# A change to a kernel

A Trainium2 kernel in Tile for eight cores. Each change is traced through the code before it is run; then its result is given, and at the end why.

## The inputs

From the reference program:

~~~python
D_MODEL = 2048
BATCH = 1
SEQ = 512
DEPTH = 1
HEAD_DIM = 128
N_Q_HEADS = 8
N_KV_HEADS = 2
Q_GROUP = N_Q_HEADS // N_KV_HEADS
ATTN_W = N_Q_HEADS * HEAD_DIM
KV_W = N_KV_HEADS * HEAD_DIM
Q_BLOCK = 128
ROPE_AXIS_DIM = HEAD_DIM // 2
ROPE_THETA = 10000.0
GRID_W = 64
CONV_W = D_MODEL // 2
CONV_K = 3
OFF_Q = 0
OFF_K = OFF_Q + ATTN_W
OFF_V = OFF_K + KV_W
OFF_CH = OFF_V + KV_W
OFF_CB = OFF_CH + CONV_W
OFF_CC = OFF_CB + CONV_W
OFF_GA = OFF_CC + CONV_W
OFF_GC = OFF_GA + D_MODEL
W_IN = OFF_GC + D_MODEL
PEER_HEADS = 8
PEER_N_KEYS = 128
PEER_N_EXPERTS = PEER_N_KEYS * PEER_N_KEYS
PEER_DK = 256
PEER_HALF = PEER_DK // 2
PEER_TOPK = 16
PEER_CHUNK = 128
PLE_DIM = 256
EPS = 1e-6
kernel_name = 'hybrid_gqa_shortconv_peer_encoder_block'
_drawn_inputs = setup_float32
def setup_float32(seed: int = 0) -> dict:
    key = jax.random.key(0)
    ks = jax.random.split(key, 20)
    f32 = jnp.float32
    nrm = lambda k, shape, s: jax.random.normal(k, shape, f32) * s
    gain = lambda k, shape: 1.0 + 0.05 * jax.random.normal(k, shape, f32)
    return {
        'x': nrm(ks[0], (BATCH, SEQ, D_MODEL), 1.0),
        'p': nrm(ks[1], (DEPTH, BATCH, SEQ, PLE_DIM), 1.0),
        'g_mix': gain(ks[2], (DEPTH, D_MODEL)),
        'w_in': nrm(ks[3], (DEPTH, D_MODEL, W_IN), D_MODEL ** -0.5),
        'g_q': gain(ks[4], (DEPTH, HEAD_DIM)),
        'g_k': gain(ks[5], (DEPTH, HEAD_DIM)),
        'conv_w': nrm(ks[6], (DEPTH, CONV_K, CONV_W), CONV_K ** -0.5),
        'w_attn_out': nrm(ks[7], (DEPTH, ATTN_W, D_MODEL), ATTN_W ** -0.5),
        'w_conv_out': nrm(ks[8], (DEPTH, CONV_W, D_MODEL), CONV_W ** -0.5),
        'w_out': nrm(ks[9], (DEPTH, D_MODEL, D_MODEL), D_MODEL ** -0.5),
        'g_ffn': gain(ks[10], (DEPTH, D_MODEL)),
        'w_peer_q': nrm(ks[11], (DEPTH, D_MODEL, PEER_HEADS * PEER_DK), D_MODEL ** -0.5),
        'peer_sub_keys': nrm(ks[12], (DEPTH, PEER_HEADS, 2, PEER_N_KEYS, PEER_HALF), PEER_HALF ** -0.5),
        'peer_u': nrm(ks[13], (DEPTH, PEER_N_EXPERTS, D_MODEL), D_MODEL ** -0.5),
        'peer_v': nrm(ks[14], (DEPTH, PEER_N_EXPERTS, D_MODEL), PEER_HEADS ** -0.5),
        'g_ple': gain(ks[15], (DEPTH, D_MODEL)),
        'w_ple': nrm(ks[16], (DEPTH, PLE_DIM, D_MODEL), PLE_DIM ** -0.5),
        'w_ple_gate': nrm(ks[17], (DEPTH, D_MODEL, D_MODEL), D_MODEL ** -0.5),
    }
def setup_float32(seed=0):
    import zlib
    import numpy as np
    out = dict(_drawn_inputs(seed))
    spreads = {}
    factors = {'g_q': 8.0, 'g_k': 7.56, 'g_ple': 6.606}
    for name, (base, spread) in spreads.items():
        noise = np.random.default_rng([zlib.crc32(name.encode()), seed]).standard_normal(out[name].shape)
        drawn = base * np.exp(spread * noise) if base else spread * noise
        out[name] = __import__('jax').numpy.asarray(drawn.astype(out[name].dtype))
    for name, factor in factors.items():
        out[name] = (out[name] * factor).astype(out[name].dtype)
    return out
def setup_inputs():
    return {k: jnp.asarray(v).astype(jnp.bfloat16) for k, v in setup_float32(0).items()}
~~~

## The kernel

This version passes the check below. Parts that the changes do not touch are left out, as marked.

~~~python
import contextlib
import numpy as np
import concourse.bass as bass
from concourse import mybir
from concourse.libnrt import PhysicalAddress
from concourse.replica_groups import get_dma_mask_from_physical, logical_to_physical_core_id
BF = mybir.dt.bfloat16
FP16 = mybir.dt.float16
F32 = mybir.dt.float32
U32 = mybir.dt.uint32
ALU = mybir.AluOpType
ACTF = mybir.ActivationFunctionType
AX = ("core_a", "core_b", "hbm")
GROUPS = [list(range(8))]
K = 1024
EPS = 1e-6
SEQ, D = 512, 2048
OFF_K, OFF_V, OFF_CH, OFF_CB, OFF_CC, OFF_GA, OFF_GC = 1024, 1280, 1536, 2560, 3584, 4608, 6656
def input_shard_spec():
    return {
        "p": (None, None, AX, None),
        "conv_w": (None, None, AX),
        "w_attn_out": (None, None, AX),
        "w_conv_out": (None, None, AX),
        "w_out": (None, AX, None),
        "w_peer_q": (None, None, AX),
        "peer_sub_keys": (None, AX, None, None, None),
        "peer_u": (None, AX, None),
        "peer_v": (None, AX, None),
    }
def _tables():
    inv = 10000.0 ** (-np.arange(0, 64, 2, dtype=np.float32) / 64.0)
    p = np.arange(128)
    row = np.stack([2 * i + p // 64 for i in range(4)], 1).astype(np.float32)
    ang = np.concatenate(
        [(row[:, :, None] * inv[None, None, :]).reshape(128, 128), (p % 64).astype(np.float32)[:, None] * inv[None, :]], 1
    )
    return np.concatenate([np.cos(ang), np.sin(ang)], axis=1).astype(np.float32)
def kernel(tc, ins, outs):
    nc = tc.nc
    out = outs[0]
    eye = np.concatenate([np.eye(128), np.tile(np.arange(128), (128, 1))], axis=1).astype(np.float16)
# ... lines 43 to 61 left out
    tok = nc.sync.snap(pid * 64)
    st = contextlib.ExitStack()
    with st:
        st.enter_context(tc.manual_schedule(engines={mybir.EngineType.PE, mybir.EngineType.SP}))
        mem = st.enter_context(tc.tile_pool(name="mem", bufs=1))
        psp = st.enter_context(tc.tile_pool(name="psp", bufs=8, space=bass.MemoryType.PSUM))
        def T(name, shape, dt, off):
            return mem.tile(shape, dt, name=name, offset=int(off))
        nps = [0]
        def P(dt=F32):
            nps[0] += 1
            n = 512 if dt == F32 else 1024
            return psp.tile([128, n], dt, name=f"ps{nps[0]}", tag="bank")
        B0 = 192 * K
# ... lines 76 to 79 left out
        iota = T("iota", [128, 128], FP16, B0 + 768)
        onesb = T("onesb", [128, 128], BF, B0 + 1024)
        identf2 = T("identf2", [128, 128], F32, B0 + 1536)
        gv = T("gv", [128, 64], F32, B0 + 2048)
# ... lines 84 to 87 left out
        epst = T("epst", [128, 1], F32, small + 800)
        nc.gpsimd.memset(epst[:], EPS)
        mhalf = T("mhalf", [128, 1], F32, small + 768)
        nc.gpsimd.memset(mhalf[:], -0.5)
        def rsqrt(dst, src, shape):
            nc.gpsimd.tensor_tensor(out=dst, in0=src, in1=mhalf[:].to_broadcast(shape), op=ALU.pow)
        gr = T("gr", [64, 128], BF, small)
        nc.vector.memset(gr[:], 0.0)
        warm = T("warm", [128, 1], F32, small + 928)
        nc.scalar.activation(out=warm[:], in_=epst[:], func=ACTF.Sqrt)
        xts = []
        for i in range(4):
# ... lines 100 to 109 left out
        def load_w(name, off, cols, base):
            t = T(name, [128, 16, cols], BF, base)
            nc.sync.dma_start(out=t[:], in_=w_in[:, :, bass.ds(off, cols)])
            return t
# ... lines 114 to 127 left out
        wcb = load_w("wcb", own + OFF_CB, 128, 20 * K)
        nc.vector.memset(onesb[:], 1.0)
        identh = c16[:, 0:128]
        nc.gpsimd.tensor_copy(identb[:], identh)
        nc.gpsimd.tensor_copy(iota[:], c16[:, 128:256])
        gps = P(BF)
        nc.tensor.transpose(gps[:, 0:64], gr[:], identb[0:64, 0:64])
        identh2 = T("identh", [128, 128], FP16, B0 + 256)
        nc.gpsimd.tensor_copy(identh2[:], identh)
        nc.gpsimd.tensor_copy(identf2[:], identh)
        nc.gpsimd.tensor_scalar(out=halfb[:], in0=identh, scalar1=0.5, scalar2=None, op0=ALU.mult)
        gqk = T("gqk", [128, 2, 128], F32, 99 * K)
        gqs = T("gqs", [128, 2, 128], F32, 100 * K)
        nc.gpsimd.tensor_copy(gqk[:], gqb[:])
        gh = gqk[:].rearrange("p n (a h j) -> p (n a) h j", a=2, h=2)
        gsh = gqs[:].rearrange("p n (a h j) -> p (n a) h j", a=2, h=2)
        nc.gpsimd.tensor_scalar(out=gsh[:, :, 0, :], in0=gh[:, :, 1, :], scalar1=-1.0, scalar2=None, op0=ALU.mult)
        nc.gpsimd.tensor_copy(gsh[:, :, 1, :], gh[:, :, 0, :])
        ra = T("ra", [128, 4, 128], F32, 104 * K)
        rb = T("rb", [128, 4, 128], F32, 106 * K)
# ... lines 148 to 151 left out
        ):
# ... lines 153 to 156 left out
            for h in range(2):
                nc.gpsimd.tensor_tensor(
                    out=d5[:, :, 0, h, :], in0=crow, in1=g5[:, 0, h, :].unsqueeze(1).to_broadcast([128, nt, 32]),
                    op=ALU.mult,
                )
                nc.gpsimd.tensor_tensor(
                    out=d5[:, :, 1, h, :], in0=ccol.unsqueeze(1).to_broadcast([128, nt, 32]),
                    in1=g5[:, 1, h, :].unsqueeze(1).to_broadcast([128, nt, 32]), op=ALU.mult,
                )
        ssq = T("ssq", [128, 4, 2], F32, small + 256)
# ... lines 167 to 169 left out
        def square(i):
            ca = 1152 if i == 3 else 1472
            nc.scalar.activation(out=xns[i][:, 0:ca], in_=xts[i][:, 0:ca], func=ACTF.Square, accum_out=ssq[:, i, 0:1])
            nc.vector.scalar_tensor_tensor(
                out=xns[i][:, ca:D], in0=xts[i][:, ca:D], scalar=1.0, in1=xts[i][:, ca:D], op0=ALU.mult, op1=ALU.mult,
                accum_out=ssq[:, i, 1:2],
            )
        def norm_stat(i):
            nc.vector.tensor_tensor(out=ssq[:, i, 0:1], in0=ssq[:, i, 0:1], in1=ssq[:, i, 1:2], op=ALU.add)
            nc.scalar.activation(
                out=ssq[:, i, 0:1], in_=ssq[:, i, 0:1], func=ACTF.Sqrt, scale=1.0 / D, bias=epst[:]
            )
        def norm_mult(i):
            nc.vector.reciprocal(rst[:, i : i + 1], ssq[:, i, 0:1])
            for cs in (slice(0, 1024), slice(1024, D)) if i == 3 else (slice(0, D),):
                nc.vector.tensor_scalar(
                    out=xns[i][:, cs], in0=xts[i][:, cs], scalar1=rst[:, i : i + 1], scalar2=None, op0=ALU.mult
                )
        def x_transposes(i):
            for dt in range(16):
                o = 256 * (dt % 4) + 128 * (i % 2)
                nc.tensor.transpose(
                    hps[4 * (i // 2) + dt // 4][:, o : o + 128], xns[i][:, 128 * dt : 128 * (dt + 1)], c16[:, 0:128]
                )
        hT = T("hT", [128, 16, 512], FP16, 144 * K)
        def h_evac(hf, on_act):
            for dt in range(16):
                o = 256 * (dt % 4)
                src = hps[4 * hf + dt // 4][:, o : o + 256]
                dst = hT[:, dt, 256 * hf : 256 * hf + 256]
                if dt in on_act:
                    nc.scalar.activation(out=dst, in_=src, func=ACTF.Copy, scale=gv[:, dt : dt + 1])
                else:
                    nc.vector.tensor_scalar(out=dst, in0=src, scalar1=gv[:, dt : dt + 1], scalar2=None, op0=ALU.mult)
        def zhalf(ps, w, c0, hf):
            for dt in range(16):
                nc.tensor.matmul(
                    ps[:, 256 * hf : 256 * hf + 256], lhsT=w[:, dt, c0 : c0 + 128],
                    rhs=hT[:, dt, 256 * hf : 256 * hf + 256], start=(hf == 0 and dt == 0), stop=(dt == 15),
                    skip_group_check=True,
                )
        square(0)
# ... lines 212 to 235 left out
        def zcol(w, c0=0):
            ps = P()
            for dt in range(16):
                nc.tensor.matmul(
                    ps[:], lhsT=w[:, dt, c0 : c0 + 128], rhs=hT[:, dt, :], start=(dt == 0), stop=(dt == 15)
                )
            return ps
        def gate_tanh(nm, pss, off):
            res = []
            for ct, ps in enumerate(pss):
                sg = T(f"sg{nm}{ct}", [128, 512], F32, off + 2 * K * ct)
                nc.scalar.activation(out=sg[:], in_=ps[:], func=ACTF.Tanh, scale=0.5)
                res.append(sg)
            return res
        def evac(i, dst, src):
            if i % 2 == 0:
                nc.scalar.copy(dst, src)
            else:
                nc.vector.tensor_copy(dst, src)
        u_in = ins["peer_u"][0].rearrange("(i j) d -> i j d", j=128)
        UN = [40, 44, 24, 28]
        un, uT = [], []
        def load_un(e):
            t = T(f"un{e}", [128, D], BF, UN[e] * K)
            nc.sync.dma_start(out=t[:], in_=u_in[e])
            un.append(t)
        def transpose_un():
            e = len(uT)
            ut = T(f"uT{e}", [128, 16, 128], BF, 64 * K + 4 * K * e)
            for hh in range(2):
                ps = P(BF)
                for j in range(8):
                    dt = 8 * hh + j
                    nc.tensor.transpose(ps[:, 128 * j : 128 * (j + 1)], un[e][:, 128 * dt : 128 * (dt + 1)], identb[:])
                evac(0 if e else hh, ut[:, 8 * hh : 8 * hh + 8, :].rearrange("p a b -> p (a b)"), ps[:])
            uT.append(ut)
        qq = T("qq", [128, 4, 128], FP16, 116 * K)
# ... lines 273 to 276 left out
        def norm_rope(ps, n, s0, sq, qn, t1, t2, a_tab, b_tab, dst):
            for k in range(n):
                nc.scalar.activation(
                    out=sq[:, k, :], in_=ps[:, 128 * k : 128 * k + 128], func=ACTF.Square,
                    accum_out=qst[:, s0 + k, 0:1],
                )
            nc.scalar.activation(
                out=qst[:, s0 : s0 + n, 0], in_=qst[:, s0 : s0 + n, 0], func=ACTF.Sqrt, scale=1.0 / 128.0, bias=epst[:]
            )
            nc.vector.reciprocal(qst[:, s0 : s0 + n, 1], qst[:, s0 : s0 + n, 0])
            for k in range(n):
                nc.vector.tensor_scalar(
                    out=qn[:, k, :], in0=ps[:, 128 * k : 128 * k + 128], scalar1=qst[:, s0 + k, 1:2], scalar2=None,
                    op0=ALU.mult,
                )
            nc.gpsimd.tensor_tensor(out=t1[:], in0=qn[:], in1=a_tab, op=ALU.mult)
            qnh = qn[:].rearrange("p n (a h j) -> p (n a) h j", a=2, h=2)
            t2h = t2[:].rearrange("p n (a h j) -> p (n a) h j", a=2, h=2)
            rbh = b_tab.rearrange("p n (a h j) -> p (n a) h j", a=2, h=2)
            for h in range(2):
                nc.vector.tensor_tensor(
                    out=t2h[:, :, h, :], in0=qnh[:, :, 1 - h, :], in1=rbh[:, :, h, :], op=ALU.mult
                )
            nc.vector.tensor_tensor(out=dst, in0=t1[:], in1=t2[:], op=ALU.add)
        kvp = P()
        for dt in range(16):
            nc.tensor.matmul(
                kvp[:, 0:256], lhsT=hT[:, dt, bass.ds(ptok, 128)], rhs=wkv[:, dt, :], start=(dt == 0), stop=(dt == 15)
            )
        nc.scalar.copy(kvs[:, 128:256], kvp[:, 128:256])
        norm_rope(
            kvp, 1, 4, T("ksq", [128, 1, 128], F32, 119 * K), T("kn", [128, 1, 128], F32, 119 * K + 512),
            T("kt1", [128, 1, 128], F32, 117 * K), T("kt2", [128, 1, 128], F32, 117 * K + 512), rka[:], rkb[:],
            kvs[:, 0:128].bitcast(FP16).unsqueeze(1),
        )
        with tc.collective(replica_groups=GROUPS, shared_outs=[kva[:]], sems=1) as cc:
            inc = cc.remote_dma_broadcast_einops(kva[:], kvs[:], remote_sem=cc.sems[0], repeat="R p f -> S p R f")
            cc.wait_inc(cc.sems[0], inc, acquire=[kva[:]])
        wgc = T("wgc", [128, 16, 256], BF, 32 * K)
        nc.gpsimd.tensor_copy(wgc[0:1, 0, 0:1], kvs[0:1, 0:1])
        nc.sync.dma_start(out=wgc[:], in_=w_in[:, :, bass.ds(own2 + OFF_GC, 256)])
        wao = T("wao", [128, 8, 256], BF, 56 * K)
# ... lines 319 to 329 left out
        for hh in range(2):
            ps = P()
            for k in range(2):
                i = 2 * hh + k
                for dt in range(16):
                    nc.tensor.matmul(
                        ps[:, 128 * k : 128 * k + 128], lhsT=hT[:, dt, 128 * i : 128 * (i + 1)], rhs=wq[:, dt, :],
                        start=(k == 0 and dt == 0), stop=(dt == 15), skip_group_check=True,
                    )
            norm_rope(
# ... lines 340 to 354 left out
        def softmax(i):
            sp = P()
            nc.tensor.matmul(sp[:], lhsT=qkT[:, 0, 128 * i : 128 * (i + 1)], rhs=qkT[:, 1, :], start=True, stop=True)
            mx = T(f"mx{i}", [128, 4], F32, small + 320 + 32 * i)
            nc.vector.tensor_reduce(out=mx[:, 0:1], in_=sp[:], axis=mybir.AxisListType.X, op=ALU.max)
            nc.vector.tensor_scalar(out=mx[:, 1:2], in0=mx[:, 0:1], scalar1=-scale, scalar2=None, op0=ALU.mult)
            pe = T(f"pe{i}", [128, 512], FP16, 108 * K + K * i)
            nc.scalar.activation(
                out=pe[:], in_=sp[:], func=ACTF.Exp, bias=mx[:, 1:2], scale=scale, accum_out=mx[:, 2:3]
            )
            nc.vector.reciprocal(mx[:, 3:4], mx[:, 2:3])
            nc.vector.tensor_scalar(out=pe[:], in0=pe[:], scalar1=mx[:, 3:4], scalar2=None, op0=ALU.mult)
            pes.append(pe)
        def p_transpose(i):
            tp = P(FP16)
            for s in range(4):
                nc.tensor.transpose(tp[:, 128 * s : 128 * (s + 1)], pes[i][:, 128 * s : 128 * (s + 1)], identh[:])
            pT = T(f"pT{i}", [128, 4, 128], FP16, 104 * K + K * i)
            nc.vector.tensor_copy(pT[:].rearrange("p a b -> p (a b)"), tp[:, 0:512])
            return pT
        def o_part(i, pT):
            ops = P()
            for s in range(4):
                nc.tensor.matmul(ops[:, 0:128], lhsT=kva[:, bass.ds(pslot[s], 1), 128:256].rearrange("p a f -> p (a f)"), rhs=pT[:, s, :], start=(s == 0), stop=(s == 3))
            nc.scalar.copy(oT[:, 128 * i : 128 * (i + 1)], ops[:, 0:128])
        nc.scalar.copy(chs[:], zcol(wch)[:])
        for n in range(2):
            tp = P(FP16)
            for i in range(4):
                src = (
                    qq[:, i, :]
                    if n == 0
                    else kva[:, bass.ds(pslot[i], 1), 0:128].rearrange("p a f -> p (a f)").bitcast(FP16)
                )
                nc.tensor.transpose(tp[:, 128 * i : 128 * (i + 1)], src, identh[:])
# ... lines 390 to 398 left out
        softmax(3)
        nc.vector.tensor_tensor(out=cu[:, 1:513], in0=ccp[:], in1=chs[:], op=ALU.mult)
        nc.gpsimd.tensor_scalar(out=acc[:], in0=cu[:, 0:512], scalar1=gv[:, 50:51], scalar2=None, op0=ALU.mult)
        cbp = P()
        pts = []
# ... lines 404 to 407 left out
        for sc_ in (1, 2):
            nc.vector.scalar_tensor_tensor(
                out=acc[:], in0=cu[:, sc_ : sc_ + 512], scalar=gv[:, 50 + sc_ : 51 + sc_], in1=acc[:],
                op0=ALU.mult, op1=ALU.add,
            )
        for i in range(4):
            o_part(i, pts[i])
        nc.vector.tensor_tensor(out=cvT[:], in0=cbp[:], in1=acc[:], op=ALU.mult)
        cva = T("cva", [128, 8, 512], BF, 136 * K)
        oa = T("oa", [128, 8, 512], BF, 128 * K)
        with tc.collective(replica_groups=GROUPS, shared_outs=[cva[:], oa[:]], sems=2) as cc:
            inc = cc.remote_dma_broadcast_einops(cva[:], cvT[:], remote_sem=cc.sems[0], repeat="R p f -> S p R f")
            cc.wait_inc(cc.sems[0], inc, acquire=[cva[:]])
            inc = cc.remote_dma_broadcast_einops(oa[:], oT[:], remote_sem=cc.sems[1], repeat="R p f -> S p R f")
            cc.wait_inc(cc.sems[1], inc, acquire=[oa[:]])
        sgc = gate_tanh("c", [zcol(wgc, 0), zcol(wgc, 128)], 124 * K)
        wpl = T("wpl", [128, 2, D], BF, 0)
        nc.gpsimd.tensor_copy(wpl[0:1, 0, 0:1], oT[0:1, 0:1])
        nc.sync.dma_start(out=wpl[:], in_=ins["w_ple"][0].rearrange("(k p) n -> p k n", p=128))
        po = T("po", [64, 256], BF, 8 * K)
        nc.sync.dma_start(out=po[:], in_=ins["p"][0, 0])
        NPE = 4
# ... lines 430 to 440 left out
        for ct in range(2):
# ... lines 442 to 447 left out
            nc.vector.scalar_tensor_tensor(
                out=t2[:], in0=sgc[ct][:], scalar=1.0, in1=yc[:], op0=ALU.add, op1=ALU.mult
            )
            mt2.append(t2)
        for ct in range(2):
# ... lines 453 to 458 left out
            nc.vector.scalar_tensor_tensor(
                out=t1[:], in0=sga[ct][:], scalar=1.0, in1=ya[:], op0=ALU.add, op1=ALU.mult
            )
            m = T(f"m{ct}", [128, 512], BF, 116 * K + K * ct)
            nc.vector.tensor_tensor(out=m[:], in0=t1[:], in1=mt2[ct][:], op=ALU.add)
            ms.append(m)
        transpose_un()
        WG = [(0, 4), (4, 4), (8, 4), (12, 2), (14, 2)]
        s2 = [T(f"s2_{g}", [128, 8, n, 64], BF, 144 * K + K * d0) for g, (d0, n) in enumerate(WG)]
        r2 = [T(f"r2_{g}", [128, 8, 64 * n], BF, 128 * K + K * d0) for g, (d0, n) in enumerate(WG)]
        x1g = T("x1g", [128, 16, 64], F32, 32 * K)
        sq1 = T("sq1", [128, 16, 64], BF, 36 * K)
        ple = T("ple", [128, 2, 512], F32, small + 2560)
        def ple_transposes():
            ptp = P(BF)
            for k in range(2):
                nc.tensor.transpose(ptp[:, 64 * k : 64 * (k + 1)], po[:, 128 * k : 128 * (k + 1)], identb[0:64, 0:64])
            pT2 = T("pT2", [128, 2, 64], BF, 8 * K + 512)
            nc.vector.tensor_copy(pT2[:].rearrange("p a b -> p (a b)"), ptp[:, 0:128])
            return pT2
        def ple_product(pT2, h):
            ps = P()
            for k in range(2):
                for q in range(4):
                    nc.tensor.matmul(
                        ps[32 * q : 32 * q + 32, :], lhsT=pT2[:, k, 32 * h : 32 * h + 32],
                        rhs=wpl[:, k, 512 * q : 512 * q + 512], start=(k == 0), stop=(k == 1), skip_group_check=True,
                    )
            nc.scalar.activation(out=ple[:, h, :], in_=ps[:], func=ACTF.Copy, scale=0.5)
        with tc.collective(replica_groups=GROUPS, shared_outs=[r[:] for r in r2], sems=len(WG)) as cc:
            for g, (d0, n) in enumerate(WG):
                for j in range(n):
                    dt = d0 + j
                    ps = P()
                    for ct in range(2):
# ... lines 494 to 497 left out
                inc = cc.remote_dma_broadcast_einops(
                    r2[g][:], s2[g][:].rearrange("p s a t -> p s (a t)"), remote_sem=cc.sems[g],
                    rearrange="R p S f -> S p R f",
                )
                cc.wait_inc(cc.sems[g], inc, acquire=[r2[g][:]])
            ssp = P()
            def x1_sum(g):
                d0, n = WG[g]
                w = 64 * n
                ps = P()
                for r in range(8):
                    nc.tensor.matmul(ps[:, 0:w], lhsT=halfb[:], rhs=r2[g][:, r, :], start=(r == 0), stop=False)
                nc.tensor.matmul(
                    ps[:, 0:w], lhsT=identb[:], rhs=xoT[:, d0 : d0 + n, :].rearrange("p a t -> p (a t)"),
                    start=False, stop=True,
                )
                gs = slice(d0, d0 + n)
                nc.scalar.activation(out=sq1[:, gs, :].rearrange("p a t -> p (a t)"), in_=ps[:, 0:w], func=ACTF.Square)
                nc.vector.tensor_tensor(
                    out=x1g[:, gs, :], in0=ps[:, 0:w].rearrange("p (a t) -> p a t", t=64),
                    in1=gv[:, 16 + d0 : 16 + d0 + n].unsqueeze(2).to_broadcast([128, n, 64]), op=ALU.mult,
                )
                nc.vector.tensor_copy(x1[:, gs, :].rearrange("p a t -> p (a t)"), ps[:, 0:w])
            def x1_squares(g):
                d0, n = WG[g]
                for dt in range(d0, d0 + n):
                    nc.tensor.matmul(ssp[:, 0:64], lhsT=onesb[:], rhs=sq1[:, dt, :], start=(dt == 0), stop=(dt == 15))
            pT2 = ple_transposes()
            x1_sum(0)
            nc.scalar.activation(out=warm[:], in_=sq1[:, 0, 0:1], func=ACTF.Sqrt)
            x1_sum(1)
            ple_product(pT2, 0)
# ... lines 530 to 538 left out
        rs1 = T("rs1", [128, 64], F32, small + 512)
        nc.scalar.activation(out=rs1[:], in_=ssp[:, 0:64], func=ACTF.Sqrt, scale=1.0 / D, bias=epst[:])
        nc.vector.reciprocal(rs1[:], rs1[:])
        h2o = T("h2o", [128, 16, 64], FP16, 54 * K)
        for k in range(4):
            ks = slice(4 * k, 4 * k + 4)
            nc.vector.tensor_tensor(
                out=h2o[:, ks, :], in0=x1g[:, ks, :], in1=rs1[:].unsqueeze(1).to_broadcast([128, 4, 64]), op=ALU.mult
            )
        h2 = [T(f"h2_{k}", [128, 8, 256], FP16, 144 * K + 4 * K * k) for k in range(4)]
        with tc.collective(replica_groups=GROUPS, shared_outs=[h[:] for h in h2], sems=4) as cc:
            for k in range(4):
                inc = cc.remote_dma_broadcast_einops(
                    h2[k][:], h2o[:, 4 * k : 4 * k + 4, :].rearrange("p a t -> p (a t)"), remote_sem=cc.sems[k],
                    repeat="R p f -> S p R f",
                )
                cc.wait_inc(cc.sems[k], inc, acquire=[h2[k][:]])
        while len(uT) < NPE:
            transpose_un()
        def h2k(dt):
            return h2[dt // 4][:, :, 64 * (dt % 4) : 64 * (dt % 4) + 64]
# ... lines 560 to 574 left out
        def u_tile():
            e = len(hid)
            hd = T(f"hid{e}", [128, 512], BF, 176 * K + K * e)
            ps = P()
            for dt in range(16):
                nc.tensor.matmul(ps[:], lhsT=uT[e][:, dt, :], rhs=h2k(dt), start=(dt == 0), stop=(dt == 15))
            nc.scalar.activation(out=hd[:], in_=ps[:], func=ACTF.Gelu)
            hid.append(hd)
        u_tile()
        sc = T("sc", [128, 4, 2, 128], F32, 160 * K)
        sc2 = T("sc2", [128, 4, 2, 128], F32, 164 * K)
        for i in range(4):
            ps = P()
            for a in range(2):
                nc.tensor.matmul(
                    ps[:, 128 * a : 128 * (a + 1)], lhsT=pqs[:, a, 128 * i : 128 * (i + 1)], rhs=keysT[:, a, :],
                    start=(a == 0), stop=True, skip_group_check=True,
                )
            nc.scalar.copy(sc[:, i, :, :].rearrange("p a b -> p (a b)"), ps[:, 0:256])
        for e in range(1, 4):
            u_tile()
        iota8 = T("iota8", [128, 128, 8], FP16, 76 * K)
        nc.gpsimd.tensor_copy(iota8[:], iota[:].unsqueeze(2).to_broadcast([128, 128, 8]))
        for e in range(4, 7):
            u_tile()
        NEG = -3.0e38
# ... lines 601 to 615 left out
        for i in range(4):
            nc.vector.tensor_tensor(
                out=cand[:, i, :].rearrange("p (a b) -> p a b", b=16),
                in0=sv[:, i, 0, :].unsqueeze(2).to_broadcast([128, 16, 16]),
                in1=sv[:, i, 1, :].unsqueeze(1).to_broadcast([128, 16, 16]), op=ALU.add,
            )
            nc.vector.max(tv[:, i, 0:8], cand[:, i, :])
            nc.vector.match_replace(cand2[:, i, :], tv[:, i, 0:8], cand[:, i, :], NEG)
            nc.vector.max(tv[:, i, 8:16], cand2[:, i, :])
            nc.vector.max_index(tp[:, i, 0:8], tv[:, i, 0:8], cand[:, i, :])
            nc.vector.max_index(tp[:, i, 8:16], tv[:, i, 8:16], cand2[:, i, :])
        pk = T("pk", [128, 4, 3, 16], FP16, 170 * K)
        tau = T("tau", [128, 2, 4, 16], U32, 170 * K + 512)
        taf = T("taf", [128, 2, 4, 16], F32, 171 * K)
        nc.vector.tensor_scalar(out=tau[:, 0], in0=tp[:], scalar1=4, scalar2=None, op0=ALU.logical_shift_right)
        nc.vector.tensor_scalar(out=tau[:, 1], in0=tp[:], scalar1=15, scalar2=None, op0=ALU.bitwise_and)
        nc.vector.tensor_copy(taf[:].rearrange("p a b c -> p (a b c)"), tau[:].rearrange("p a b c -> p (a b c)"))
        eq = T("eq", [128, 4, 16, 16], F32, 136 * K)
        for a in range(2):
            nc.vector.tensor_tensor(
                out=eq[:].rearrange("p a b c -> p (a b) c"),
                in0=taf[:, a].rearrange("p b c -> p (b c)").unsqueeze(2).to_broadcast([128, 64, 16]),
                in1=iota[:, 0:16].unsqueeze(1).to_broadcast([128, 64, 16]), op=ALU.is_equal,
            )
            nc.vector.tensor_tensor(
                out=eq[:], in0=eq[:], in1=sif[:, :, a, :].unsqueeze(2).to_broadcast([128, 4, 16, 16]), op=ALU.mult
            )
            with nc.allow_low_precision("integers below 128 are exact in fp16"):
                nc.vector.tensor_reduce(out=pk[:, :, a, :], in_=eq[:], axis=mybir.AxisListType.X, op=ALU.add)
        ex = T("ex", [128, 4, 16], F32, 171 * K + 512)
        es = T("es", [128, 8], F32, 171 * K + 768)
        nc.vector.tensor_tensor(
            out=ex[:], in0=tv[:], in1=tv[:, :, 0:1].to_broadcast([128, 4, 16]), op=ALU.subtract
        )
        nc.scalar.activation(out=ex[:], in_=ex[:], func=ACTF.Exp)
        nc.vector.tensor_reduce(out=es[:, 0:4], in_=ex[:], axis=mybir.AxisListType.X, op=ALU.add)
        nc.vector.reciprocal(es[:, 4:8], es[:, 0:4])
        nc.vector.tensor_tensor(
            out=pk[:, :, 2, :], in0=ex[:], in1=es[:, 4:8].unsqueeze(2).to_broadcast([128, 4, 16]), op=ALU.mult
        )
        kp = P(FP16)
        for i in range(4):
            nc.tensor.transpose(
                kp[0:48, 128 * i : 128 * (i + 1)], pk[:, i].rearrange("p a b -> p (a b)"), identh[:]
            )
        pkT = T("pkT", [48, 512], FP16, small + 1024)
        nc.vector.tensor_copy(pkT[:], kp[0:48, 0:512])
        dpool = st.enter_context(tc.tile_pool(name="dpk", bufs=1, space=bass.MemoryType.DRAM))
        pkd = dpool.tile([3, 8, 16, 64], FP16, name="pkd")
        it = T("it", [128, 3, 64], FP16, small + 2048)
        mark = T("mark", [1, 16], FP16, small + 960)
        nc.vector.tensor_copy(mark[:], pk[0:1, 0, 0, :])
        with tc.collective(replica_groups=GROUPS, shared_outs=[pkd[:], mark[:]], sems=1) as cc:
            inc = cc.remote_dma_broadcast_einops(
                pkd[:], pkT[:], remote_sem=cc.sems[0], rearrange="R (a k) (S t) -> S a R k t", sizes={"a": 3, "t": 64},
            )
            cc.wait_inc(cc.sems[0], inc, acquire=[pkd[:]])
        nc.sync.dma_start(out=it[:], in_=pkd[:].rearrange("a h k t -> (h k) a t"))
        v_in = ins["peer_v"][0].rearrange("(i j) d -> j i d", j=128)
        vt = []
        for b in range(4):
            t = T(f"v{b}", [128, 4, D], BF, 16 * K * b)
            if b == 0:
                nc.gpsimd.tensor_copy(t[0:1, 0, 0:1], it[0:1, 0, 0:1])
            nc.sync.dma_start(out=t[:], in_=v_in[:, 4 * b : 4 * b + 4, :])
            vt.append(t)
        gsn = T("gsn", [128, 128, 64], FP16, 128 * K)
        def g_chunk(c):
            b = c % 3
            ts = slice(8 * c, 8 * c + 8)
            p1 = T(f"p1_{c}", [128, 128, 8], FP16, 64 * K + 4 * K * b)
            p2 = T(f"p2_{c}", [128, 128, 8], FP16, 66 * K + 4 * K * b)
            nc.vector.tensor_tensor(
                out=p2[:], in0=iota8[:], in1=it[:, 1, ts].unsqueeze(1).to_broadcast([128, 128, 8]), op=ALU.is_equal
            )
            nc.vector.tensor_tensor(
                out=p1[:], in0=iota8[:], in1=it[:, 0, ts].unsqueeze(1).to_broadcast([128, 128, 8]), op=ALU.is_equal
            )
            nc.vector.tensor_tensor(
                out=p1[:], in0=p1[:], in1=it[:, 2, ts].unsqueeze(1).to_broadcast([128, 128, 8]), op=ALU.mult
            )
            for hh in range(2):
                ps = P()
                for q in range(4):
                    nc.tensor.matmul(
                        ps[:, 128 * q : 128 * (q + 1)], lhsT=p2[:, :, 4 * hh + q], rhs=p1[:, :, 4 * hh + q],
                        start=(q == 0), stop=True, skip_group_check=True,
                    )
                evac(0, gsn[:, :, 8 * c + 4 * hh : 8 * c + 4 * hh + 4], ps[:].rearrange("p (t i) -> p i t", i=128))
        c = 0
        for n in (0, 0, 1, 3, 3, 1):
            u_tile()
            for _ in range(n):
                g_chunk(c)
                c += 1
        gr5 = T("gr5", [128, 8, 16 * 64], FP16, 160 * K)
        with tc.collective(replica_groups=GROUPS, shared_outs=[gr5[:]], sems=1) as cc:
            inc = cc.remote_dma_broadcast_einops(
                gr5[:], gsn[:].rearrange("p (s i) t -> p s (i t)", s=8), remote_sem=cc.sems[0],
                rearrange="R p S f -> S p R f",
            )
            cc.wait_inc(cc.sems[0], inc, acquire=[gr5[:]])
        while len(hid) < 16:
            u_tile()
        for e in range(16):
            hv = hid[e][:].rearrange("p (r t) -> p r t", t=64)
            nc.vector.tensor_tensor(out=hv, in0=hv, in1=gr5[:, :, 64 * e : 64 * e + 64], op=ALU.mult)
        wg = []
        g_in = ins["w_ple_gate"][0].rearrange("(k p) n -> p k n", p=128)
        for b in range(4):
            t = T(f"wg{b}", [128, 4, D], BF, 64 * K + 16 * K * b)
            if b == 0:
                nc.gpsimd.tensor_copy(t[0:1, 0, 0:1], gr5[0:1, 0, 0:1])
            nc.sync.dma_start(out=t[:], in_=g_in[:, 4 * b : 4 * b + 4, :])
            wg.append(t)
        VG = [[(0, 4), (4, 4), (8, 4), (12, 4)], [(0, 4), (4, 4), (8, 4), (12, 2), (14, 2)]]
        s6 = [
            [T(f"s6_{h}_{g}", [128, 8, n, 32], BF, 128 * K + 2 * K * (g % 2)) for g, (d0, n) in enumerate(VG[h])]
            for h in range(2)
        ]
        r6 = [
            [T(f"r6_{h}_{g}", [128, 8, 32 * n], BF, 144 * K + 8 * K * h + 512 * d0) for g, (d0, n) in enumerate(VG[h])]
            for h in range(2)
        ]
        x2 = [T(f"x2_{h}", [128, 4, 4, 32], F32, 160 * K + 2 * K * h) for h in range(2)]
        x2g = [T(f"x2g_{h}", [128, 16, 32], BF, 164 * K + K * h) for h in range(2)]
        sq2 = [T(f"sq2_{h}", [128, 16, 4, 32], BF, 166 * K) for h in range(2)]
        xnf = [T(f"xnf_{h}", [128, 512], F32, 170 * K + 2 * K * h) for h in range(2)]
        rs2 = [T(f"rs2_{h}", [128, 1], F32, 174 * K + 32 * h) for h in range(2)]
        th = [T(f"th_{h}", [128, 512], F32, 136 * K + 4 * K * h) for h in range(2)]
        fin = [T(f"fin_{h}", [128, 512], BF, 138 * K + 4 * K * h) for h in range(2)]
        NC7 = [1, 2]
        fa = [
            [T(f"fa_{h}_{c}", [128, 8, 512 // NC7[h]], BF, 144 * K + 8 * K * h + 4 * K * c) for c in range(NC7[h])]
            for h in range(2)
        ]
        ov = out[0].rearrange("(r h t) (q f) -> h q t r f", r=8, h=2, q=4)
        ssn, lg = [None, None], [None, None]
        def v_group(cc, sem, h, g, e_outer=False):
            d0, n = VG[h][g]
            pss = [None] * n
            order = [(e, j) for e in range(16) for j in range(n)] if e_outer else [(e, j) for j in range(n) for e in range(16)]
            for e, j in order:
                if e == 0:
                    pss[j] = P()
                dt = d0 + j
                nc.tensor.matmul(
                    pss[j][:, 0:256], lhsT=vt[e // 4][:, e % 4, 128 * dt : 128 * (dt + 1)],
                    rhs=hid[e][:].rearrange("p (s t) -> p s t", t=64)[:, :, 32 * h : 32 * h + 32],
                    start=(e == 0), stop=(e == 15),
                )
                if e == 15:
                    evac(0, s6[h][g][:, :, j, :], pss[j][:, 0:256].rearrange("p (s t) -> p s t", t=32))
            inc = cc.remote_dma_broadcast_einops(
                r6[h][g][:], s6[h][g][:].rearrange("p s a t -> p s (a t)"), remote_sem=sem, rearrange="R p S f -> S p R f",
            )
            cc.wait_inc(sem, inc, acquire=[r6[h][g][:]])
        def x2_sum(h, g, on_pe):
            d0, n = VG[h][g]
            w = 32 * n
            x2p = x2[h][:, d0 % 4 : d0 % 4 + n, d0 // 4, :]
            if on_pe:
                ps = P()
                for r in range(8):
                    nc.tensor.matmul(ps[:, 0:w], lhsT=identb[:], rhs=r6[h][g][:, r, :], start=(r == 0), stop=(r == 7))
                tot = ps[:, 0:w]
            else:
                f4 = T(f"f4_{h}_{g}", [128, 4, w], F32, 132 * K)
                f2 = T(f"f2_{h}_{g}", [128, 2, w], F32, 134 * K)
                f1 = T(f"f1_{h}_{g}", [128, w], F32, 135 * K)
                nc.vector.tensor_tensor(out=f4[:], in0=r6[h][g][:, 0:4, :], in1=r6[h][g][:, 4:8, :], op=ALU.add)
                nc.vector.tensor_tensor(out=f2[:], in0=f4[:, 0:2, :], in1=f4[:, 2:4, :], op=ALU.add)
                nc.vector.tensor_tensor(out=f1[:], in0=f2[:, 0, :], in1=f2[:, 1, :], op=ALU.add)
                tot = f1[:]
            nc.vector.tensor_tensor(
                out=x2p, in0=tot.rearrange("p (a t) -> p a t", t=32), in1=x1[:, d0 : d0 + n, 32 * h : 32 * h + 32], op=ALU.add
            )
            nc.vector.tensor_tensor(
                out=x2g[h][:, d0 : d0 + n, :], in0=x2p,
                in1=gv[:, 32 + d0 : 32 + d0 + n].unsqueeze(2).to_broadcast([128, n, 32]), op=ALU.mult,
            )
            x2b = x2p.unsqueeze(2).to_broadcast([128, n, 4, 32])
            nc.vector.tensor_tensor(out=sq2[h][:, d0 : d0 + n], in0=x2b, in1=x2b, op=ALU.mult)
        def gate_logits(h, g):
            d0, n = VG[h][g]
            for dt in range(d0, d0 + n):
                nc.tensor.matmul(
                    ssn[h][:, 0:1], lhsT=sq2[h][:, dt].rearrange("p q t -> p (q t)"), rhs=onesb[:, 0:1],
                    start=(dt == 0), stop=(dt == 15),
                )
            for dt in range(d0, d0 + n):
                for q in range(4):
                    nc.tensor.matmul(
                        lg[h][32 * q : 32 * q + 32, :], lhsT=x2g[h][:, dt, :],
                        rhs=wg[dt // 4][:, dt % 4, 512 * q : 512 * q + 512], start=(dt == 0), stop=(dt == 15),
                        skip_group_check=True,
                    )
        def x2_transposes(h):
            xp = P()
            for k in range(4):
                nc.tensor.transpose(
                    xp[:, 128 * k : 128 * k + 128], x2[h][:, k].rearrange("p q t -> p (q t)"), identf2[:]
                )
            nc.scalar.copy(xnf[h][:], xp[:])
        def finish_half(h):
            nc.vector.tensor_scalar(
                out=rs2[h][:], in0=ssn[h][:, 0:1], scalar1=4.0 / D, scalar2=4.0 * EPS, op0=ALU.mult, op1=ALU.add
            )
            rsqrt(rs2[h][:], rs2[h][:], [128, 1])
            w = 512 // NC7[h]
            for c in range(NC7[h]):
                cs = slice(w * c, w * c + w)
                nc.scalar.activation(out=th[h][:, cs], in_=lg[h][:, cs], func=ACTF.Tanh, scale=rs2[h][:])
                nc.vector.scalar_tensor_tensor(
                    out=th[h][:, cs], in0=th[h][:, cs], scalar=1.0, in1=ple[:, h, cs], op0=ALU.add, op1=ALU.mult
                )
                nc.vector.tensor_tensor(out=fin[h][:, cs], in0=th[h][:, cs], in1=xnf[h][:, cs], op=ALU.add)
            with tc.collective(
                replica_groups=GROUPS, shared_outs=[f[:] for f in fa[h]], sems=NC7[h], stream="first half" if h == 0 else None
            ) as cc:
                for arm in tc.SwitchCoreId([mybir.EngineType.Pool], n=128):
                    rank = arm.logical % 8
                    chip = arm.logical - rank
                    phys = [logical_to_physical_core_id(chip + r) for r in range(8)]
                    dst = PhysicalAddress.from_phys(phys[0], node_id=arm.node_id_4)
                    masks = [get_dma_mask_from_physical(q, phys[0]) for q in phys]
                    for c in range(NC7[h]):
                        cc.remote_dma(
                            fa[h][c][:, rank, :], fin[h][:, w * c : w * c + w], remote_sem=cc.sems[c], pid=dst.pnc,
                            routing_id=dst.rid, dma_engine_mask=masks[rank],
                        )
                    if rank == 0:
                        for c in range(NC7[h]):
                            cc.wait_inc(cc.sems[c], sum(m.bit_count() for m in masks), acquire=[fa[h][c][:]])
        def store_half(h):
            w = 512 // NC7[h]
            with tc.If(pid == 0):
                for c in range(NC7[h]):
                    for q in range(4):
                        nc.sync.dma_start(
                            out=ov[h, q][:, :, w * c : w * c + w], in_=fa[h][c][32 * q : 32 * q + 32, :, :]
                        )
        def e6(h, gs):
            return tc.collective(replica_groups=GROUPS, shared_outs=[r6[h][g][:] for g in gs], sems=len(gs))
        with e6(0, range(4)) as cc:
            for g in range(4):
                v_group(cc, cc.sems[g], 0, g, g == 0)
                if g >= 1:
                    x2_sum(0, g - 1, False)
        with e6(1, (0, 1)) as cc:
            v_group(cc, cc.sems[0], 1, 0)
            x2_sum(0, 3, False)
            ssn[0], lg[0] = P(), P()
            for g in range(3):
                gate_logits(0, g)
            v_group(cc, cc.sems[1], 1, 1)
            gate_logits(0, 3)
            x2_transposes(0)
        finish_half(0)
        with e6(1, (2, 3, 4)) as cc:
            x2_sum(1, 0, False)
            v_group(cc, cc.sems[0], 1, 2)
            ssn[1], lg[1] = P(), P()
            gate_logits(1, 0)
            x2_sum(1, 1, False)
            store_half(0)
            v_group(cc, cc.sems[1], 1, 3)
            x2_sum(1, 2, False)
            gate_logits(1, 1)
            v_group(cc, cc.sems[2], 1, 4)
            gate_logits(1, 2)
            x2_sum(1, 3, True)
            gate_logits(1, 3)
            x2_sum(1, 4, True)
            x2_transposes(1)
            gate_logits(1, 4)
        finish_half(1)
        store_half(1)
~~~

## The check

Each version is built for the chip and then run in the instruction-level simulator with its race detector on. The run must end, and the outputs must be finite and agree with the reference within bounds. A version can fail by a data race, a semaphore race, a deadlock, NaN or inf, wrong values, a read of memory that it has not written, or a refusal by the build. The simulator fills memory that was never written with NaN and refuses most reads of bytes that still belong to an earlier tile. Tile gives a tile its slot at its first write; tiles of one tag take their slots in the order in which the code first writes them, while other ready work may be reordered; a deadlock over slots is found when the kernel is built.

## Change 1, to the kernel above

~~~diff
--- before.py
+++ after.py
@@ -751,6 +751,8 @@
         ]
         ov = out[0].rearrange("(r h t) (q f) -> h q t r f", r=8, h=2, q=4)
         ssn, lg = [None, None], [None, None]
+        c4d = T("c4d", [128, 1], BF, 174 * K + 96)
+        nc.gpsimd.memset(c4d[:], 4.0 / D)
         def v_group(cc, sem, h, g, e_outer=False):
             d0, n = VG[h][g]
             pss = [None] * n
@@ -795,13 +797,20 @@
                 in1=gv[:, 32 + d0 : 32 + d0 + n].unsqueeze(2).to_broadcast([128, n, 32]), op=ALU.mult,
             )
             x2b = x2p.unsqueeze(2).to_broadcast([128, n, 4, 32])
-            nc.vector.tensor_tensor(out=sq2[h][:, d0 : d0 + n], in0=x2b, in1=x2b, op=ALU.mult)
+            if on_pe:
+                nc.scalar.activation(out=sq2[h][:, d0 : d0 + n], in_=x2b, func=ACTF.Square)
+            else:
+                nc.vector.tensor_tensor(out=sq2[h][:, d0 : d0 + n], in0=x2b, in1=x2b, op=ALU.mult)
         def gate_logits(h, g):
             d0, n = VG[h][g]
             for dt in range(d0, d0 + n):
                 nc.tensor.matmul(
-                    ssn[h][:, 0:1], lhsT=sq2[h][:, dt].rearrange("p q t -> p (q t)"), rhs=onesb[:, 0:1],
+                    ssn[h][:, 0:1], lhsT=sq2[h][:, dt].rearrange("p q t -> p (q t)"), rhs=c4d[:],
                     start=(dt == 0), stop=(dt == 15),
+                )
+            if d0 + n == 16:
+                nc.gpsimd.tensor_scalar(
+                    out=rs2[h][:], in0=ssn[h][:, 0:1], scalar1=4.0 * EPS, scalar2=-0.5, op0=ALU.add, op1=ALU.pow
                 )
             for dt in range(d0, d0 + n):
                 for q in range(4):
@@ -810,18 +819,13 @@
                         rhs=wg[dt // 4][:, dt % 4, 512 * q : 512 * q + 512], start=(dt == 0), stop=(dt == 15),
                         skip_group_check=True,
                     )
-        def x2_transposes(h):
-            xp = P()
-            for k in range(4):
+        def x2_transposes(h, xp, ks):
+            for k in ks:
                 nc.tensor.transpose(
                     xp[:, 128 * k : 128 * k + 128], x2[h][:, k].rearrange("p q t -> p (q t)"), identf2[:]
                 )
-            nc.scalar.copy(xnf[h][:], xp[:])
+            nc.scalar.copy(xnf[h][:, 128 * ks[0] : 128 * ks[-1] + 128], xp[:, 128 * ks[0] : 128 * ks[-1] + 128])
         def finish_half(h):
-            nc.vector.tensor_scalar(
-                out=rs2[h][:], in0=ssn[h][:, 0:1], scalar1=4.0 / D, scalar2=4.0 * EPS, op0=ALU.mult, op1=ALU.add
-            )
-            rsqrt(rs2[h][:], rs2[h][:], [128, 1])
             w = 512 // NC7[h]
             for c in range(NC7[h]):
                 cs = slice(w * c, w * c + w)
@@ -857,6 +861,7 @@
                         )
         def e6(h, gs):
             return tc.collective(replica_groups=GROUPS, shared_outs=[r6[h][g][:] for g in gs], sems=len(gs))
+        st.enter_context(tc.manual_schedule(engines={mybir.EngineType.DVE, mybir.EngineType.Activation}))
         with e6(0, range(4)) as cc:
             for g in range(4):
                 v_group(cc, cc.sems[g], 0, g, g == 0)
@@ -870,7 +875,7 @@
                 gate_logits(0, g)
             v_group(cc, cc.sems[1], 1, 1)
             gate_logits(0, 3)
-            x2_transposes(0)
+            x2_transposes(0, P(), range(4))
         finish_half(0)
         with e6(1, (2, 3, 4)) as cc:
             x2_sum(1, 0, False)
@@ -881,13 +886,15 @@
             store_half(0)
             v_group(cc, cc.sems[1], 1, 3)
             x2_sum(1, 2, False)
+            v_group(cc, cc.sems[2], 1, 4)
+            x2_sum(1, 3, True)
             gate_logits(1, 1)
-            v_group(cc, cc.sems[2], 1, 4)
             gate_logits(1, 2)
-            x2_sum(1, 3, True)
             gate_logits(1, 3)
+            xp = P()
+            x2_transposes(1, xp, range(2))
             x2_sum(1, 4, True)
-            x2_transposes(1)
+            x2_transposes(1, xp, range(2, 4))
             gate_logits(1, 4)
         finish_half(1)
         store_half(1)
~~~

### Trace

1. The diff, hunk by hunk.
 - Hunk 1: new tile `c4d` [128,1] BF at 174K+96, filled with `4.0 / D` by a gpsimd memset.
 - Hunk 2: in `x2_sum`, the square into `sq2` moves to ScalarE when `on_pe`. In `gate_logits`, the rhs becomes `c4d[:]`, and after the last group a gpsimd `tensor_scalar` writes `rs2[h]` from `ssn[h][:, 0:1]`.
 - Hunk 3: `x2_transposes` takes `xp` and `ks` and copies only those columns. `finish_half` loses the DVE affine and the `rsqrt` call.
 - Hunk 4: a second `manual_schedule` is entered, for DVE and Activation.
 - Hunk 5: the half-0 call passes `P(), range(4)`.
 - Hunk 6: in the last collective, `v_group(…, 1, 4)` and `x2_sum(1, 3, True)` move ahead of `gate_logits(1, 1)`, and the transposes are split around `x2_sum(1, 4, True)`.

2. `c4d`: do its two bytes overlap a live tile? `rs2` sits at 174K and 174K+32, 4 bytes each. `xnf` ends at 170K + 2K + 2K = 174K. `hid` begins at 176K. 174K+96 to 174K+98 is free of these. The value 4/2048 = 2^-9 is exact in bf16. It is written by the memset under its own name before the first matmul reads it, and Tile derives that wait. Closed.

3. Does the arithmetic still agree? Before: `rs2 = (ssn·4/D + 4·EPS)^-0.5`, with ssn the sum against ones. Now the matmul forms ssn·4/D directly, since `c4d` is a constant on all 128 contraction rows. Then `op0=ALU.add` with 4·EPS and `op1=ALU.pow` with -0.5 give the same quantity. lhsT is [128,128] bf16 and rhs [128,1] bf16, so the output is [128,1] in `ssn[h][:, 0:1]`, as before. Closed for values.

4. When does the new statistic run? The condition is `d0 + n == 16`. For h=0, groups end at 4, 8, 12, 16, so it fires only at g=3. For h=1, groups end at 4, 8, 12, 14, 16, so it fires only at g=4. In both cases the matmul with dt=15 carries `stop=True` and is issued just before, so the sum is complete. `finish_half` then reads `rs2[h]` as the scale of the Tanh, after this write under the same name. Closed for ordering.

5. Which engine and memory does that statistic use? The line is `nc.gpsimd.tensor_scalar(out=rs2[h][:], in0=ssn[h][:, 0:1], …)`. `ssn[0], lg[0] = P(), P()` and `ssn[1], lg[1] = P(), P()` make `ssn[h]` a tile of `psp`, whose pool has `space=bass.MemoryType.PSUM`. So in0 is a PSUM operand of a Pool instruction. Question: does some line first copy the column to SBUF? The removed pair did so: `nc.vector.tensor_scalar` read `ssn[h]` on DVE and put the affine result in `rs2[h]`, an SBUF tile; `rsqrt` on gpsimd then touched only `rs2` and `mhalf`. The new hunk fuses both onto gpsimd and leaves no copy. The instruction names gpsimd explicitly, so engine picking cannot move it. The Trainium skill's page "PSUM — Partial Sum Buffer" states that GpSimd has no PSUM read or write port and that a GpSimd op with a PSUM operand fails the compiler's verifier. The first such instruction is traced at `gate_logits(0, 3)`, unconditionally. This is a finding.

6. The ScalarE square: is x2b legal there? `x2p` is `x2[h][:, d0 % 4 : …, d0 // 4, :]`, SBUF F32, [128,2,32] for groups 3 and 4 of half 1; broadcast gives [128,2,4,32], and `sq2[1][:, 12:14]` has the same shape. Partition comes from dim 0 and the broadcast is a zero step on a read. Square is already used on this engine. It reads `x2p` after the DVE add, a cross-engine dependency that Tile tracks. Closed.

7. The split transposes: are x2 columns k=0,1 complete before the first pair? Groups 0 to 2 of half 1 have d0 = 0, 4, 8 with n=4, and fill k=0..3 at block indices 0, 1, 2. Group 3 (12,2) fills k=0,1 at index 3. Group 4 (14,2) has 14 % 4 = 2 and fills k=2,3 at index 3. `x2_transposes(1, xp, range(2))` follows `x2_sum(1, 3, True)`, and the second call follows `x2_sum(1, 4, True)`. The copies cover columns 0..256 and 256..512, the whole of `xnf[1]`. ScalarE reading the first half and TensorE writing the second are in one bank; the language's bank tracking serializes accesses of two engines to one tile. Half 0 uses range(4), columns 0..512. Closed.

8. Bank slots in the last collective: live long are `ssn[1]`, `lg[1]`, and `xp` later, three of 8. `v_group(…, 1, 3)` and `(…, 1, 4)` take two each with an evacuation apiece, and each `x2_sum` on PE takes one, read by DVE alone. At the start `ssn[0]` and `lg[0]` may still be held, released by the half-0 statistic and Tanh, which do not depend on later half-1 work. Peak demand can recycle evacuated slots, because first writes follow program order. No cycle appears.

9. Moved group: does `x2_sum(1, 3, True)` read before arrival? `v_group(cc, cc.sems[1], 1, 3)` holds the send and `wait_inc(… acquire=[r6[1][3]])` and precedes it. Semaphore index 2 for group 4 is unchanged. `s6_1_4` shares 128K with `s6_1_2`, as in the old order. Closed.

10. The second `manual_schedule` covers DVE and Activation in written order. How it nests with the first is not shown; no data cycle follows from the written order, since each consumer is written after its producer.

11. Weighing: values, tiles, banks and transfer order hold up. The one fault is the PSUM operand on gpsimd in `gate_logits`, met on every build before any simulation. Forecast: the build refuses the kernel on that instruction.

Verdict before the run: the build refuses it (chance of passing: 3 in 100).

### Result

The version was refused by the build.

~~~text
AssertionError: tensor_scalar on nc.gpsimd: op0=add and op1=pow must each be one of bypass, add, subtract, mult, max, min, is_equal, is_gt, is_ge, is_le, is_lt, the Pool engine's TENSOR_SCALAR op set (neuron-cc: NCC_IXCG966 "Instruction engine check failed (Pool)"; a bit-vector op pair is a Vector-engine-only form there, NCC_IBIR766). not_equal and the bit-vector ops run on nc.vector.tensor_scalar; divide, pow, mod and abs_max on neither engine's tensor_scalar
~~~

## Trying a fix

The message refuses the new `nc.gpsimd.tensor_scalar` in `gate_logits`: `op0=ALU.add` is in the Pool engine's set, but `op1=ALU.pow` is not, and `pow` is in neither engine's `tensor_scalar`. Step 5 names the same instruction for another fault, which the message does not reach: `in0=ssn[h][:, 0:1]` lies in PSUM, which Pool cannot read. The repair has to move the read to an engine with a PSUM port and take `pow` out of `tensor_scalar`; the power can be left to a form that Pool has. VectorE can add `4.0 * EPS` into the SBUF tile `rs2[h]`, and `rsqrt` then applies `pow` by `nc.gpsimd.tensor_tensor`, as the passing kernel did. Moving only one of the two operations would leave the other fault. Both stay in `gate_logits`, ahead of the gate matmuls, where the change wanted the statistic.

~~~diff
--- before.py
+++ after.py
@@ -810,7 +810,8 @@
                 )
             if d0 + n == 16:
-                nc.gpsimd.tensor_scalar(
-                    out=rs2[h][:], in0=ssn[h][:, 0:1], scalar1=4.0 * EPS, scalar2=-0.5, op0=ALU.add, op1=ALU.pow
-                )
+                nc.vector.tensor_scalar(
+                    out=rs2[h][:], in0=ssn[h][:, 0:1], scalar1=4.0 * EPS, scalar2=None, op0=ALU.add
+                )
+                rsqrt(rs2[h][:], rs2[h][:], [128, 1])
             for dt in range(d0, d0 + n):
                 for q in range(4):
~~~

VectorE may read `ssn[h]`, and `rsqrt` on `rs2[h]` is the call that the passing kernel made. The values match, because `c4d` already supplies 4/D. In the written order of VectorE the add waits only for earlier matmuls, so no cycle appears. What remains open is what the first refusal hid: how the second `manual_schedule` nests with the first, and a Pool compute instruction inside the collective block. These leave a moderate risk. Chance of passing: 72 in 100.

The patched version passed the check.

The run confirms that the patched version passes, second `manual_schedule` included; it was not run on a chip. The patch cures the fault for the check. It gives up only the single fused Pool instruction, and the statistic stays ahead of the gate matmuls. The forecast's "waits only for earlier matmuls" is false: `rs2` lies in bytes of `gr5`, 160K to 176K, so its first write also waits for `gr5`'s last use.

## Why change 1 failed

The limit belongs to the instruction form, and the message is the source of it. Before the change, each operation had a form and an engine that take it: VectorE read `ssn[h]` from PSUM and did the affine step, and Pool took the power by `tensor_tensor` with `mhalf[:].to_broadcast(shape)`, on SBUF alone. The PSUM operand is a second illegality, by the Trainium skill's PSUM page; no run reported it.

On a chip. The build refuses this version, so no program exists and nothing reaches a chip.

The trace in hindsight. The refusal was forecast on the right instruction, but by a cause the message does not report. Step 5's PSUM operand is a true fault by the PSUM page, yet the assertion names the op pair. Step 3 accepted "`op1=ALU.pow` with -0.5" for its value and tested no op set. Step 11's words "The one fault is the PSUM operand on gpsimd" are false: the line has two. Step 2 left out `gr5`, whose bytes reach 176K and cover `c4d`; Tile holds the memset until the last use of `gr5`, so its conclusion stands. Step 10 left open how the second `manual_schedule` nests with the first; the patched version keeps that line and passed, which settles it for the check. Steps 4, 6, 7 and 9 stand, and the patched version keeps those edits.

To carry over. When an edit fuses operations into one instruction, or moves one to another engine or instruction form, check each op against that engine's set for that instruction form, and each operand's memory against what the engine can reach; `pow` in `tensor_tensor` does not license `pow` in `tensor_scalar`.
